# A change to a kernel

A Trainium2 kernel in Tile for eight cores. Each change is traced through the code before it is run; then its result is given, and at the end why.

## The inputs

From the reference program:

~~~python
D_MODEL = 1024
BATCH = 1
SEQ = 512
DEPTH = 1
HEAD_DIM = 64
NSA_HEADS = D_MODEL // (2 * HEAD_DIM)
NSA_KV_GROUPS = max(1, NSA_HEADS // 4)
NSA_HPG = NSA_HEADS // NSA_KV_GROUPS
NSA_CMP_LEN = 32
NSA_CMP_STRIDE = 16
NSA_CMP_HID = 128
NSA_SEL_BLOCK = 64
NSA_SEL_TOP = 16
NSA_WINDOW = 512
NSA_Q_CHUNK = 64
MOBA_HEADS = D_MODEL // (2 * HEAD_DIM)
MOBA_BLOCK = 256
MOBA_TOP = 3
MOBA_Q_CHUNK = 32
N_EXPERTS = 32
TOP_K = 4
D_FF = 1024
SWIGLU_LIMIT = 7.0
SWIGLU_ALPHA = 1.702
MOE_BLOCK = 128
EPS = 1e-6
NEG = -1e30
FORCE_SCORE = 1e4
NSA_W = NSA_HEADS * HEAD_DIM
NSA_KV_W = NSA_KV_GROUPS * HEAD_DIM
MOBA_W = MOBA_HEADS * HEAD_DIM
MIX_W = NSA_W + MOBA_W
IN_WIDTHS = (NSA_W, NSA_KV_W, NSA_KV_W, NSA_KV_W, NSA_KV_W, NSA_KV_W, NSA_KV_W,
             3 * NSA_HEADS, MOBA_W, MOBA_W, MOBA_W)
IN_W = sum(IN_WIDTHS)
kernel_name = 'hybrid_nsa_moba_moe_block'
_gather_blocks = jax.vmap(jax.vmap(lambda blocks, idx: blocks[idx]))
_drawn_inputs = setup_float32
def setup_float32(seed: int = 0) -> dict:
    key = jax.random.key(0)
    ks = jax.random.split(key, 21)
    n = jax.random.normal
    f32 = jnp.float32
    D = D_MODEL
    return {
        'x': n(ks[0], (BATCH, SEQ, D), f32),
        'c': n(ks[1], (BATCH, D), f32),
        'ada_w': n(ks[2], (DEPTH, D, 6 * D), f32) * (0.5 * D ** -0.5),
        'ada_b': n(ks[3], (DEPTH, 6 * D), f32) * 0.01,
        'ln1_g': 1.0 + 0.01 * n(ks[4], (DEPTH, D), f32),
        'ln2_g': 1.0 + 0.01 * n(ks[5], (DEPTH, D), f32),
        'w_in': n(ks[6], (DEPTH, D, IN_W), f32) * D ** -0.5,
        'nsa_q_gain': 1.0 + 0.01 * n(ks[7], (DEPTH, HEAD_DIM), f32),
        'nsa_k_gain': 1.0 + 0.01 * n(ks[8], (DEPTH, HEAD_DIM), f32),
        'nsa_cmp_pos': 0.1 * n(ks[9], (DEPTH, 2, NSA_CMP_LEN, HEAD_DIM), f32),
        'nsa_cmp_w1': n(ks[10], (DEPTH, 2, NSA_CMP_LEN * HEAD_DIM, NSA_CMP_HID), f32) * (NSA_CMP_LEN * HEAD_DIM) ** -0.5,
        'nsa_cmp_w2': n(ks[11], (DEPTH, 2, NSA_CMP_HID, HEAD_DIM), f32) * NSA_CMP_HID ** -0.5,
        'moba_q_gain': 1.0 + 0.01 * n(ks[12], (DEPTH, HEAD_DIM), f32),
        'moba_k_gain': 1.0 + 0.01 * n(ks[13], (DEPTH, HEAD_DIM), f32),
        'w_out': n(ks[14], (DEPTH, MIX_W, D), f32) * MIX_W ** -0.5,
        'router_w': n(ks[15], (DEPTH, D, N_EXPERTS), f32) * D ** -0.5,
        'router_b': 0.01 * n(ks[16], (DEPTH, N_EXPERTS), f32),
        'exp_w1': n(ks[17], (DEPTH, N_EXPERTS, D, 2 * D_FF), f32) * D ** -0.5,
        'exp_b1': 0.01 * n(ks[18], (DEPTH, N_EXPERTS, 2 * D_FF), f32),
        'exp_w2': n(ks[19], (DEPTH, N_EXPERTS, D_FF, D), f32) * D_FF ** -0.5,
        'exp_b2': 0.01 * n(ks[20], (DEPTH, N_EXPERTS, D), f32),
    }
def setup_float32(seed=0):
    import zlib
    import numpy as np
    out = dict(_drawn_inputs(seed))
    spreads = {}
    factors = {'ada_b': 3.58,
     'ln1_g': 8.0,
     'ln2_g': 4.694,
     'nsa_q_gain': 8.0,
     'nsa_k_gain': 8.0,
     'nsa_cmp_pos': 4.675,
     'moba_q_gain': 8.0,
     'moba_k_gain': 8.0,
     'router_b': 4.72,
     'exp_b1': 24.57,
     'exp_b2': 64.0}
    for name, (base, spread) in spreads.items():
        noise = np.random.default_rng([zlib.crc32(name.encode()), seed]).standard_normal(out[name].shape)
        drawn = base * np.exp(spread * noise) if base else spread * noise
        out[name] = jnp.asarray(drawn.astype(out[name].dtype))
    for name, factor in factors.items():
        out[name] = (out[name] * factor).astype(out[name].dtype)
    return out
def setup_inputs():
    return {k: jnp.asarray(v).astype(jnp.bfloat16) for k, v in setup_float32(0).items()}
~~~

## The kernel

This version passes the check below. Parts that the changes do not touch are left out, as marked.

~~~python
import numpy as np
import ml_dtypes
from contextlib import ExitStack
from concourse import bass, mybir
BF = mybir.dt.bfloat16
F32 = mybir.dt.float32
FH = mybir.dt.float16
I32 = mybir.dt.int32
ACT = mybir.ActivationFunctionType
ALU = mybir.AluOpType
AX = mybir.AxisListType
DEP = mybir.DependencyInfo(mybir.DependencyClass.Sync, mybir.DependencyReason.DATA)
GROUP = [list(range(8))]
ALL8 = ("core_a", "core_b", "hbm")
S, D, DFF, NE, EPC = 512, 1024, 1024, 32, 4
NEG = -30000.0
CAP = 128
C_ID, C_MQ, C_TRI, C_IOTA, C_CMQ, C_SEL16, C_SEL = 0, 128, 256, 384, 512, 636, 652
C_N = 908
KA = 3 * 512 + 31
WC = 579
def input_shard_spec():
    return {
        "exp_w1": (None, ALL8, None, None),
        "exp_b1": (None, ALL8, None),
        "exp_w2": (None, ALL8, None, None),
    }
def _consts():
    c = np.zeros((128, C_N), np.float32)
    p = np.arange(128)[:, None]
    f = np.arange(128)[None, :]
    c[:, C_ID:C_ID + 128] = p == f
    c[:, C_MQ:C_MQ + 128] = np.where(f <= p, 0, NEG)
# ... lines 34 to 36 left out
    for i in range(4):
        t = i * 128 + p
        c[:, C_CMQ + 31 * i:C_CMQ + 31 * i + 31] = np.where(16 * n[None, :] + 31 <= t, 0, NEG)
    c[:, C_SEL16:C_SEL16 + 16] = np.arange(16)[None, :] == p % 16
    m = np.arange(64)[None, :]
    for i in range(4):
        c[:, C_SEL + 64 * i:C_SEL + 64 * i + 64] = m == i * 16 + (p % 16)
# ... lines 44 to 62 left out
class Arena:
    def __init__(self, pool, start, size):
        self.pool, self.at, self.end = pool, start, start + size
    def tile(self, shape, dt, name):
        n = mybir.dt.size(dt)
        for s in shape[1:]:
            n *= s
        n = (n + 31) // 32 * 32
        assert self.at + n <= self.end, (name, self.at, n, self.end)
        t = self.pool.tile(shape, dt, name=name, offset=self.at)
        self.at += n
        return t
def kernel(tc, ins, outs):
    nc = tc.nc
    out = outs[0]
    cin = nc.inline_tensor(_consts(), name="kc_consts")
    qa_np, ka_np = _aug()
    qa_in = nc.inline_tensor(qa_np, name="kc_qaug")
    ka_in = nc.inline_tensor(ka_np, name="kc_kaug")
    pid = nc.sync.partition_id()
    pidg = nc.gpsimd.partition_id()
    KB = 1024
    E0 = 24 * KB
    W0 = 80 * KB
    NS = 6
    X0 = 176 * KB
    with ExitStack() as es:
        M = es.enter_context(tc.sbuf_pool(name="M", bufs=1))
        PS = es.enter_context(tc.psum_pool(name="PS", bufs=8))
        nb = [0]
        def bank(shape, dt=F32, name="bk"):
            nb[0] += 1
            return PS.tile(shape, dt, name=f"{name}{nb[0]}", tag="b")
        R0 = Arena(M, 0, E0)
        E = Arena(M, E0, W0 - E0)
        def slot_arena(i, n=1):
            return Arena(M, W0 + 16 * KB * i, 16 * KB * n)
        ident_t = R0.tile([128, 128], BF, "ident_t")
        C = R0.tile([128, C_N], BF, "C")
        ones = R0.tile([128, 128], BF, "ones")
        blk = R0.tile([128, 128], BF, "blk")
        identh = R0.tile([128, 128], FH, "identh")
        identf = R0.tile([128, 128], F32, "identf")
        epsn = {n: R0.tile([128, 1], F32, f"eps{n}") for n in (D, 64)}
        one1 = R0.tile([1, 1], FH, "one1")
        x2p = R0.tile([64, D], F32, "x2p")
        x2T = R0.tile([128, 8, 64], FH, "x2T")
        g2b = R0.tile([128, D], FH, "g2b")
        gown = R0.tile([64, NE + 1], FH, "gown")
        gn_ = R0.tile([64, NE], FH, "gn_")
        rg = R0.tile([128, 4], F32, "rg")
        GoT = R0.tile([NE, 64], FH, "GoT")
        b2s = R0.tile([NE, D], BF, "b2s")
        mod2 = R0.tile([128, 8, 4], FH, "mod2")
        m2r = R0.tile([32, 128], FH, "m2r")
        h2all = [R0.tile([128, 4, D // 2], FH, f"h2all{j}") for j in range(2)]
        gall = R0.tile([128, 4, NE + 1], FH, "gall")
        ge = R0.tile([128, 4, EPC], F32, "ge")
        mk = R0.tile([128, 4, EPC], BF, "mk")
        slot = R0.tile([128, 4, EPC], F32, "slot")
        cnti = R0.tile([1, EPC], I32, "cnti")
        ident = ident_t[:]
        EL = Arena(M, X0, 16 * KB)
        PR = EL.tile([128, 4, D], FH, "PR")
        ada1 = EL.tile([128, 8, 256], BF, "ada1")
        wo = EL.tile([128, D], BF, "wo")
        xown = EL.tile([64, D], BF, "xown")
        win = E.tile([128, 8, WC], BF, "win")
        hT = E.tile([128, 8, S], FH, "hT")
        xt = E.tile([128, 4, D], BF, "xt")
        cw1 = [E.tile([128, 8, 128], BF, f"cw1{c}") for c in range(2)]
        wog = E.tile([128, D], FH, "wog")
        c8 = E.tile([8, 128], BF, "c8")
        cw2 = E.tile([128, 2, 64], BF, "cw2")
        gn = E.tile([3, 128], BF, "gn")
        lng = E.tile([16, 128], BF, "lng")
        posr = E.tile([8, 128], BF, "posr")
        adab = E.tile([1, 768], BF, "adab")
        rw = E.tile([128, 8, NE], BF, "rw")
        rb = E.tile([1, NE], BF, "rb")
        b1r = R0.tile([128, 128], BF, "b1r")
        rwf = E.tile([128, 8, NE], F32, "rwf")
        qTT = E.tile([68, 2 * S], FH, "qTT")
        kTT = E.tile([68, KA], FH, "kTT")
        V = E.tile([128, 4, 195], FH, "V")
        one128 = E.tile([128, 1], F32, "one128")
        gates = E.tile([128, 4, 3], F32, "gates")
        pha = E.tile([128, 8, 64], FH, "pha")
        kcS = E.tile([128, S], FH, "kcS")
        cT = E.tile([128, 8], FH, "cT")
        cf = E.tile([128, 8], F32, "cf")
        ce = E.tile([128, 8], F32, "ce")
        mine1 = E.tile([128, 2], FH, "mine1")
        mine2 = E.tile([128, 4], FH, "mine2")
        mod1 = E.tile([128, 8, 2], FH, "mod1")
        ss = E.tile([128, 4], F32, "ss")
        rs = E.tile([128, 4], F32, "rs")
        lnT = E.tile([128, 16], F32, "lnT")
        gnT = E.tile([128, 3], F32, "gnT")
        posT = E.tile([128, 8], FH, "posT")
        aT = E.tile([128, 8], F32, "aT")
        bT = E.tile([128, 8], F32, "bT")
        A2T = E.tile([128, 8], F32, "A2T")
        cst = E.tile([64, NE], F32, "cst")
        sh2b = E.tile([64, D], FH, "sh2b")
        sh2T = E.tile([128, 8], F32, "sh2T")
        ea = E.at
        h, g = pid, pid // 4
        lh, dh = pid % 4 // 2, pid % 2
        lhg, dhg = pidg % 4 // 2, pidg % 2
        big = []
        def load(dst, src, depth=4, **kw):
            ins_ = nc.sync.dma_start(dst, src, **kw)
            if len(big) >= depth:
                tc.add_manual_dep(ins_.ins, big[-depth].ins.name, DEP, reason="shallow queue")
            big.append(ins_)
        nc.sync.dma_start(c8[:], ins["c"].rearrange("o (k p) -> (o k) p", p=128))
        nc.scalar.dma_start(ident_t[:], cin[:, C_ID:C_ID + 128])
        nc.scalar.dma_start(lng[0:8, :], ins["ln1_g"].rearrange("o (k p) -> (o k) p", p=128))
        nc.scalar.dma_start(lng[8:16, :], ins["ln2_g"].rearrange("o (k p) -> (o k) p", p=128))
        av = ins["ada_w"].rearrange("l (k p) c -> (l p) k c", p=128)
        for k in range(0, 8, 4):
            load(ada1[:, k:k + 4, :], av[:, k:k + 4, bass.ds(pid * 256, 256)])
        nc.gpsimd.dma_start(adab[:, 0:256], ins["ada_b"][:, bass.ds(pidg * 256, 256)])
        nc.gpsimd.dma_start(adab[:, 256:768], ins["ada_b"][:, bass.ds(pidg * 512 + 2048, 512)])
        xv = ins["x"].rearrange("b (i p) d -> (b p) i d", p=128)
        for i in range(4):
            load(xt[:, i, :], xv[:, i, :])
        load(C[:], cin[:, :])
        wv = ins["w_in"].rearrange("l (k p) c -> (l p) k c", p=128)
        cols = [(0, h * 64, 64), (64, h * 64 + 1304, 64), (256, g * 64 + dh * 32 + 512, 32), (288, g * 64 + dh * 32 + 640, 32),
                (320, h * 64 + 1816, 64), (128, g * 64 + 768, 64), (192, g * 64 + 1024, 64), (384, g * 64 + 896, 64), (448, g * 64 + 1152, 64),
                (512, h * 64 + 2328, 64), (576, h * 3 + 1280, 3)]
        def load_cw1():
            for c in range(2):
                cv_ = ins["nsa_cmp_w1"][0, c].rearrange("(h j q e d) n -> q h e d j n", h=2, j=8, q=2, e=2)
                for q in range(2):
                    r = 64 * q + 32 * c
                    load(cw1[c][r:r + 32, :, :], cv_[q, bass.ds(lh, 1), bass.ds(dh, 1)].rearrange("h e d j n -> (h e d) j n"))
        for n_, (dst, src, n) in enumerate(cols):
            if n_ == 5:
                load_cw1()
            load(win[:, :, dst:dst + n], wv[:, :, bass.ds(src, n)], allow_slow_non_contiguous=True)
        pieces = []
        def load_piece():
            n = len(pieces)
            e, part = divmod(n, 3)
            t = slot_arena(n % NS).tile([128, 8, 1024], BF, f"w{n}")
            w1 = ins["exp_w1"][0, e].rearrange("(k p) f -> p k f", p=128)
            w2 = ins["exp_w2"][0, e].rearrange("(k p) f -> p k f", p=128)
            src = (w1[:, :, 0:1024], w1[:, :, 1024:2048], w2)[part]
            if n == 11:
# ... lines 215 to 222 left out
        def late_loads():
            ada2 = late["ada2"] = Arena(M, E0 + 9280 + 8 * KB, 8 * KB).tile([128, 8, 512], BF, "ada2")
            for k in range(0, 8, 2):
                load(ada2[:, k:k + 2, :], av[:, k:k + 2, bass.ds(pid * 512 + 2048, 512)])
            wov = ins["w_out"].rearrange("l (s q p) c -> (l s) q p c", s=2, p=64)
            for s in range(2):
                load(wo[64 * s:64 * s + 64, :], wov[s, bass.ds(pid, 1)].rearrange("q p c -> (q p) c"))
            for _ in range(NS):
                load_piece()
        MAN = {mybir.EngineType.PE, mybir.EngineType.Activation, mybir.EngineType.DVE, mybir.EngineType.Pool}
# ... lines 233 to 247 left out
        for c in range(2):
            for q in range(2):
                r = 64 * q + 32 * (1 - c)
                nc.gpsimd.memset(cw1[c][r:r + 32, :, :], 0.0)
        nc.vector.memset(one128[:], 1.0)
        for r, c, nme in ((0, 0, "nsa_q_gain"), (0, 64, "moba_q_gain"), (1, 0, "nsa_k_gain"), (1, 64, "nsa_k_gain"),
                          (2, 0, "moba_k_gain"), (2, 64, "moba_k_gain")):
            nc.gpsimd.dma_start(gn[r:r + 1, c:c + 64], ins[nme][:, :])
        ea2 = ea + 2 * KB
        assert ea2 + 7 * KB <= W0, ea2
        wt = ones[:].unsqueeze(1).to_broadcast([128, 4, 128])
        pw = bank([128, S], name="pw")
        def warm(n):
            for _ in range(n):
                nc.tensor.matmul(pw[:].rearrange("p (a b) -> p a b", a=4), ones[:], wt, start=True, stop=True)
        def rsq(dst, src, n, p=128):
            nc.scalar.activation(dst, src, ACT.Ln, bias=epsn[n][0:p])
            nc.scalar.activation(dst, dst, ACT.Exp, scale=-0.5)
        warm(6)
        pt = bank([128, 8], BF)
        nc.tensor.transpose(pt[:], c8[:], ident[0:8, 0:8])
# ... lines 269 to 275 left out
        def mod_part(w, off, mine, mod, n, sem):
            pm = bank([128, n])
            for c in range(n):
                for k in range(8):
                    nc.tensor.matmul(pm[:, c:c + 1], w[:, k, 128 * c:128 * c + 128], cT[:, k:k + 1], start=k == 0, stop=False)
                nc.tensor.matmul(pm[:, c:c + 1], adab[0:1, off + 128 * c:off + 128 * c + 128], one1[:], start=False, stop=True)
            nc.vector.tensor_copy(mine[:], pm[:])
            return cc.remote_dma_broadcast_einops(mod[:], mine[:], remote_sem=sem, repeat="R p c -> S p R c")
        warm(2)
        inc_mod1 = mod_part(ada1, 0, mine1, mod1, 2, s_mod1)
        warm(6)
        for c in range(2):
            pv_ = ins["nsa_cmp_pos"][0, c].rearrange("(h j q) d -> q h j d", h=2, q=2)
            for q in range(2):
                r = 64 * q + 32 * c
                nc.gpsimd.dma_start(posr[:, r:r + 32], pv_[q, bass.ds(lhg, 1), :, bass.ds(dhg * 32, 32)].rearrange("h j d -> (h j) d"))
        cc.wait_inc(s_mod1, inc_mod1, acquire=[mod1[:]])
        junk = [hT[:, 2 * b:2 * b + 2, :].rearrange("p a s -> p (a s)") for b in range(2)]
# ... lines 294 to 302 left out
        rsq(rs[:], ss[:], D)
        warm(3)
        dx = [Arena(M, ea2 + KB * 5 + 256 * i, 256).tile([128, 128], FH, f"dx{i}") for i in range(4)]
        for i in range(4):
            nc.vector.tensor_scalar(dx[i][:], identh[:], rs[:, i:i + 1], 32.0, ALU.mult, ALU.mult)
        def ln1_chunk(k):
            ptx = bank([128, S], name="ptx")
            for i in range(4):
                nc.tensor.matmul(ptx[:, 128 * i:128 * i + 128], xt[:, i, 128 * k:128 * k + 128], dx[i][:], start=True, stop=True)
            if k % 2:
                nc.scalar.activation(hT[:, k, :], ptx[:], ACT.Identity, bias=bT[:, k:k + 1], scale=aT[:, k:k + 1])
            else:
                nc.vector.tensor_scalar(hT[:, k, :], ptx[:], aT[:, k:k + 1], bT[:, k:k + 1], ALU.mult, ALU.add)
        nc.gpsimd.dma_start(qTT[64:68, :], qa_in[bass.ds(pidg, 1), :, :].rearrange("o r t -> (o r) t"))
        nc.gpsimd.dma_start(kTT[64:68, :], ka_in[:, :])
        nc.gpsimd.dma_start(cw2[:], ins["nsa_cmp_w2"].rearrange("l c p d -> p (l c) d"))
        vp, ap = nc.vector.partition_id(), nc.scalar.partition_id()
        lv, la = vp % 4 // 2 * 16, ap % 4 // 2 * 16
        W = 495
        qT = [qTT[:, 512 * a:512 * a + 512] for a in range(2)]
        kT = [kTT[:, 512 * a:512 * a + 512] for a in range(3)]
        kTc = kTT[:, 1536:1567]
        class Normed:
            def __init__(self, n, cols, outs_, gi):
                self.outs, self.gi, self.rows, self.cols = outs_, gi, 64 * len(outs_), cols
                self.pz = bank([self.rows, S], name="pz")
                ar = Arena(M, ea2 + 3 * KB * (n % 2), 3 * KB)
                self.sq = ar.tile([self.rows, S], BF, f"sq{n}")
                self.rr = ar.tile([self.rows, S], F32, f"rr{n}")
            def mm(self, k0, k1):
                for k in range(k0, k1):
                    nc.tensor.matmul(self.pz[:], win[:, k, self.cols:self.cols + self.rows], hT[:, k, :], start=k == 0, stop=k == 7)
            def square(self):
                nc.scalar.activation(self.sq[:], self.pz[:], ACT.Square)
            def root(self):
                rows = self.rows
                pss = bank([rows, S], name="pss")
                nc.tensor.matmul(pss[:], blk[0:rows, 0:rows], self.sq[:], start=True, stop=True)
                rsq(self.rr[:], pss[:], 64, rows)
            def scale(self):
                for b, dst in enumerate(self.outs):
                    if dst is None:
                        continue
                    r = slice(64 * b, 64 * b + 64)
                    nc.vector.scalar_tensor_tensor(dst[0:64, :], self.pz[r, :], gnT[r, self.gi:self.gi + 1], self.rr[r, :], ALU.mult, ALU.mult)
        nA = Normed(0, 0, (qT[0], qT[1]), 0)
        for k in range(10):
            if k < 8:
                ln1_chunk(k)
            if k >= 2:
                nA.mm(k - 2, k - 1)
        late_loads()
        pt = bank([128, 3], BF)
        nc.tensor.transpose(pt[:], gn[:], ident[0:3, 0:3])
        pt2 = bank([128, 8], BF)
        nc.tensor.transpose(pt2[:], posr[:], ident[0:8, 0:8])
        nA.square()
        nc.vector.tensor_copy(gnT[:], pt[:])
        nc.vector.tensor_scalar_mul(gnT[:, 1:3], gnT[:, 1:3], 8.0)
        nc.vector.tensor_copy(posT[:], pt2[:])
        nc.vector.tensor_copy(identf[:], ident)
        nC = Normed(1, 256, (None, kT[2]), 2)
        nC.mm(0, 4)
        nA.root()
        nC.mm(4, 8)
        nA.scale()
        nC.square()
        nB = Normed(2, 128, (kT[0], kT[1]), 1)
        nB.mm(0, 3)
        nC.root()
        nB.mm(3, 8)
        pz = nC.pz
        nc.vector.tensor_copy(kcS[0:64, 0:W], pz[0:64, bass.ds(lv, W)])
        nC.scale()
        nc.scalar.copy(kcS[64:128, 0:W], pz[0:64, bass.ds(la + 1, W)])
        nB.square()
        def vproj(i):
            pB = bank([128, 195], name="pB")
            for k in range(8):
                nc.tensor.matmul(pB[:], hT[:, k, 128 * i:128 * i + 128], win[:, k, 384:579], start=k == 0, stop=k == 7)
            nc.scalar.copy(V[:, i, :], pB[:])
        vproj(0)
        ph = [bank([128, 32], name="ph") for _ in range(2)]
        for c in range(2):
            for j in range(8):
                nc.tensor.matmul(ph[c][:, 0:31], cw1[c][:, j, :], kcS[:, 2 * j:2 * j + 481:16], start=j == 0, stop=j == 7)
            for j in range(8):
                nc.tensor.matmul(ph[c][:, 31:32], cw1[c][:, j, :], posT[:, j:j + 1], start=j == 0, stop=j == 7)
        CA = Arena(M, ea2 + 6 * KB, W0 - ea2 - 6 * KB)
        phs = CA.tile([128, 64], FH, "phs")
        for c in range(2):
            nc.vector.tensor_copy(phs[:, 32 * c:32 * c + 32], ph[c][:])
        inc_pha = cc.remote_dma_broadcast_einops(pha[:], phs[:], remote_sem=s_pha, repeat="R p c -> S p R c")
        nc.gpsimd.dma_start(rw[:], ins["router_w"].rearrange("l (k p) e -> (l p) k e", p=128))
        nc.gpsimd.dma_start(rb[:], ins["router_b"][:, :])
        for i in range(4):
            nc.gpsimd.dma_start(xown[16 * i:16 * i + 16, :], ins["x"][0, bass.ds(pidg * 16 + 128 * i, 16), :])
        gf = gates[:]
        m2 = mod2[:].rearrange("p r c -> p (r c)")
        def spread(off, j):
            pb = bank([128, 512], name="pb")
            for k in range(4):
                r = off + 4 * j + k
                nc.tensor.matmul(pb[:, 128 * k:128 * k + 128], identh[0:32, r:r + 1].to_broadcast([32, 128]), m2r[:], start=True, stop=True)
            return slice(512 * j, 512 * j + 512), pb
        AT = Arena(M, ea, 2 * KB)
        oT = AT.tile([128, 4, 128], FH, "oT")
        st = AT.tile([128, 4, 16], F32, "st")
        sd = AT.tile([128, 4, 31], F32, "sd")
        PTR = [ea2 + 4 * KB, ea2 + 5 * KB, E0, E0 + KB]
        Pp = Arena(M, E0 + 9280, 8 * KB).tile([128, 4, D], FH, "Pp")
        vcA = CA.tile([31, 64], FH, "vcA")
        hx = R0.tile([128, 64], F32, "hx")
        gx = R0.tile([128, 2, 31], F32, "gx")
        gu = R0.tile([128, 2, 31], F32, "gu")
        hid = CA.tile([128, 2, 31], FH, "hid")
        kcq = R0.tile([31, 64], F32, "kcq")
        kss = CA.tile([31, 1], F32, "kss")
        kcn = CA.tile([31, 64], FH, "kcn")
        att = ((qT[1], kT[2], 2), (qT[0], kT[0], 0), (qT[0], kT[1], 1))
        items = [(3, 0), (2, 0), (1, 0), (0, 0), (3, 1), (3, 2), (2, 1), None, (2, 2), (1, 1), (1, 2), (0, 1), (0, 2)]
        N = len(items)
        Ps, PTs, pos_, pss_, pts_ = {}, {}, {}, {}, {}
        poT = bank([128, 4, 128], name="poT")
        begun = set()
        def stage_s(n):
            if items[n] is None:
                psc = pss_[n] = bank([128, 4, 31], name="psc")
                nc.tensor.matmul(psc[:].rearrange("p i n -> p (i n)"), ident, C[:, C_CMQ:C_CMQ + 124], start=True, stop=False, skip_group_check=True)
                for i in range(4):
                    nc.tensor.matmul(psc[:, i, :], qT[0][:, 128 * i:128 * i + 128], kTc, start=False, stop=i == 3, skip_group_check=True)
            else:
                i, a = items[n]
                q, k, _ = att[a]
                w = 128 * (i + 1)
                ps = pss_[n] = bank([128, w], name="ps")
                nc.tensor.matmul(ps[:], q[:, 128 * i:128 * i + 128], k[:, 0:w], start=True, stop=False, skip_group_check=True)
                nc.tensor.matmul(ps[:, w - 128:w], ident, C[:, C_MQ:C_MQ + 128], start=False, stop=True, skip_group_check=True)
        def stage_max(n):
            ps = pss_[n]
            if items[n] is None:
                nc.vector.tensor_reduce(st[:, :, 3], ps[:], AX.X, ALU.max)
                nc.vector.tensor_scalar_max(st[:, :, 3], st[:, :, 3], -20000.0)
                nc.vector.tensor_tensor(sd[:], ps[:], st[:, :, 3:4].to_broadcast([128, 4, 31]), ALU.subtract)
            else:
                i, a = items[n]
                nc.vector.tensor_reduce(st[:, i, a:a + 1], ps[:], AX.X, ALU.max, negate=True)
        def stage_exp(n):
            ar = Arena(M, ea2 + KB * (n % 4), KB)
            ps = pss_.pop(n)
            if items[n] is None:
                P = ar.tile([128, 4, 31], FH, f"P{n}")
                nc.scalar.activation(P[:], sd[:], ACT.Exp)
            else:
                i, a = items[n]
                P = ar.tile([128, 128 * (i + 1)], FH, f"P{n}")
                nc.scalar.activation(P[:], ps[:], ACT.Exp, bias=st[:, i, a:a + 1], accum_out=st[:, i, 4 + a:5 + a])
            Ps[n] = P
        def stage_rc(n):
            if items[n] is None:
                nc.vector.tensor_reduce(st[:, :, 7], Ps[n][:], AX.X, ALU.add)
                nc.vector.tensor_scalar_max(st[:, :, 7], st[:, :, 7], 1e-20)
                nc.vector.reciprocal(st[:, :, 11], st[:, :, 7])
                nc.vector.tensor_mul(st[:, :, 11], st[:, :, 11], gates[:, :, 0])
            else:
                i, a = items[n]
                nc.vector.reciprocal(st[:, i, 8 + a:9 + a], st[:, i, 4 + a:5 + a])
        def stage_norm(n):
            P = Ps[n]
            if items[n] is None:
                nc.vector.tensor_mul(P[:], P[:], st[:, :, 11:12].to_broadcast([128, 4, 31]))
            else:
                i, a = items[n]
                rc = st[:, i, 8 + a:9 + a]
                if a:
                    nc.vector.tensor_scalar(P[:], P[:], rc, gates[:, i, a:a + 1], ALU.mult, ALU.mult)
                else:
                    nc.vector.tensor_scalar_mul(P[:], P[:], rc)
        def stage_t(n):
            P = Ps.pop(n)
            rows, w = (31, 512) if items[n] is None else (128, 128 * (items[n][0] + 1))
            ptp = pts_[n] = bank([rows, w], FH, "ptp")
            for j in range(w // 128):
                src = P[:, j, :] if items[n] is None else P[:, 128 * j:128 * j + 128]
                nc.tensor.transpose(ptp[:, 128 * j:128 * j + 128], src, identh[:])
        def stage_copy(n):
            ptp = pts_.pop(n)
            PT = PTs[n] = Arena(M, PTR[n % 4], KB).tile(list(ptp.shape), FH, f"PT{n}")
            if n in DVE_COPY:
                nc.vector.tensor_copy(PT[:], ptp[:])
            else:
                nc.scalar.copy(PT[:], ptp[:])
        def first(rows):
            r = rows not in begun
            begun.add(rows)
            return r
        def stage_pv(n):
            PT = PTs.pop(n)
            if items[n] is None:
                nc.tensor.matmul(poT[0:64, :, :].rearrange("p i t -> p (i t)"), vcA[:], PT[:], start=first(0), stop=True, skip_group_check=True)
                return
            i, a = items[n]
            r = 0 if a else 64
            for j in range(i + 1):
                nc.tensor.matmul(poT[r:r + 64, i, :], V[:, j, 64 * att[a][2]:64 * att[a][2] + 64], PT[:, 128 * j:128 * j + 128], start=first(r), stop=j == i, skip_group_check=True)
        def fin_a(i):
            nc.vector.tensor_copy(oT[:, i, :], poT[:, i, :])
        def fin_b(i):
            for j in range(2):
                sl = slice(512 * j, 512 * j + 512)
                pp = bank([128, 512], name="pp")
                nc.tensor.matmul(pp[:], oT[:, i, :], wog[:, sl], start=True, stop=True)
                if j or i >= 2:
                    nc.scalar.copy(Pp[:, i, sl], pp[:])
                else:
                    nc.vector.tensor_copy(Pp[:, i, sl], pp[:])
            o_sent.append(cc.remote_dma_broadcast_einops(PR[:, i, :], Pp[:, i, :], remote_sem=s_pr, rearrange="R (S t) c -> S (R t) c"))
        def cmp0():
            cc.wait_inc(s_pha, inc_pha, acquire=[pha[:]])
            pg4 = pha[:, bass.ds(pidg // 4 * 4, 4), :]
            for d in range(3):
                nc.gpsimd.tensor_add(hx[:], pg4[:, d + 1, :], pg4[:, 0, :] if d == 0 else hx[:])
            for c in range(2):
                nc.gpsimd.tensor_scalar(gx[:, c, :], hx[:, 32 * c:32 * c + 31], hx[:, 32 * c + 31:32 * c + 32], None, ALU.add)
            nc.gpsimd.tensor_mul(gu[:], gx[:], gx[:])
            nc.gpsimd.tensor_scalar(gu[:], gu[:], 0.044715, 1.0, ALU.mult, ALU.add)
            nc.gpsimd.tensor_mul(gu[:], gu[:], gx[:])
            nc.gpsimd.tensor_scalar(gu[:], gu[:], -2.0 * 0.7978845608028654, 43.0, ALU.mult, ALU.min)
        def cmp1():
            nc.scalar.activation(gu[:], gu[:], ACT.Exp)
            nc.scalar.activation(gu[:], gu[:], ACT.Ln, bias=one128[:])
            nc.scalar.activation(gu[:], gu[:], ACT.Exp, scale=-1.0)
            nc.gpsimd.tensor_mul(hid[:], gu[:], gx[:])
        def cmp2():
            pk = pos_["pk"] = bank([31, 2, 64], name="pk")
            for c in range(2):
                nc.tensor.matmul(pk[:, c, :], hid[:, c, :], cw2[:, c, :], start=True, stop=True)
            nc.scalar.activation(kcq[:], pk[:, 0, :], ACT.Square, accum_out=kss[:])
            rsq(kss[:], kss[:], 64, 31)
            nc.vector.tensor_copy(vcA[:], pk[:, 1, :])
        def cmp3():
            pk = pos_["pk"]
            nc.vector.tensor_scalar_mul(kcn[:], pk[:, 0, :], kss[:])
        def cmp4():
            pkt = bank([64, 31], FH, "pkt")
            nc.tensor.transpose(pkt[:], kcn[:], identh[0:31, 0:31])
            nc.vector.tensor_scalar_mul(kTc[0:64, :], pkt[:], gnT[0:64, 1:2])
        def mod_a():
            cc.wait_inc(s_mod2, pos_["m2"], acquire=[mod2[:]])
            pm2 = bank([32, 128], FH, "pm2")
            nc.tensor.transpose(pm2[:], m2, identh[:])
            nc.vector.tensor_copy(m2r[:], pm2[:])
            nc.gpsimd.tensor_scalar(A2T[:], m2[:, 16:24], 1.0, 32.0, ALU.add, ALU.mult)
            nc.gpsimd.tensor_mul(A2T[:], A2T[:], lnT[:, 8:16])
            nc.gpsimd.tensor_copy(sh2T[:], m2[:, 8:16])
        def mod_b(j):
            sl, pb = spread(0, j)
            nc.vector.tensor_mul(wog[:, sl], pb[:], wo[:, sl])
        def mod_c():
            nc.gpsimd.tensor_copy(rwf[:], rw[:])
            nc.gpsimd.dma_start(b1r[0:64, :], ins["exp_b1"].rearrange("l e (c p) -> (l e c) p", p=128))
            nc.gpsimd.dma_start(b2s[:], ins["exp_b2"].rearrange("l e d -> (l e) d"))
        def mod_d(j):
            sl, pb = spread(8, j)
            (nc.vector.tensor_copy, nc.scalar.copy)[j](sh2b[:, sl], pb[0:64, :])
        def mod_e():
            pcs = bank([64, NE], name="pcs")
            for k in range(8):
                nc.tensor.matmul(pcs[:], sh2T[:, k:k + 1].to_broadcast([128, 64]), rwf[:, k, :], start=k == 0, stop=False)
            nc.tensor.matmul(pcs[:], ones[0:1, 0:64], rb[:], start=False, stop=True)
            nc.vector.tensor_copy(cst[:], pcs[:])
        def mod2_mm(half):
            w = late["ada2"]
            if not half:
                pos_["pm"] = bank([128, 4], name="pm")
            pm = pos_["pm"]
            for c in (2 * half, 2 * half + 1):
                for k in range(8):
                    nc.tensor.matmul(pm[:, c:c + 1], w[:, k, 128 * c:128 * c + 128], cT[:, k:k + 1], start=k == 0, stop=False)
                nc.tensor.matmul(pm[:, c:c + 1], adab[0:1, 256 + 128 * c:384 + 128 * c], one1[:], start=False, stop=True)
            if half:
                nc.vector.tensor_copy(mine2[:], pm[:])
                pos_["m2"] = cc.remote_dma_broadcast_einops(mod2[:], mine2[:], remote_sem=s_mod2, repeat="R p c -> S p R c")
        def gate_exp():
            nc.gpsimd.tensor_scalar(gf, V[:, :, 192:195], -1.0, 80.0, ALU.mult, ALU.min)
            nc.scalar.activation(gf, gf, ACT.Exp)
            nc.vector.tensor_scalar_add(gf, gf, 1.0)
            nc.vector.reciprocal(gf, gf)
        DVE_COPY = {9, 10, 11, 12}
        c_step = {items[n]: n + 5 for n in range(N)}
        extra = {0: [cmp0, lambda: vproj(1)], 1: [nB.root, lambda: vproj(2)], 2: [nB.scale, lambda: vproj(3)], 3: [cmp1, lambda: mod2_mm(0)],
                 4: [lambda: mod2_mm(1), gate_exp, cmp2], 5: [cmp3], 6: [cmp4], 9: [mod_a], 10: [lambda: mod_b(0), mod_c], 11: [lambda: mod_b(1)]}
        free = 0
        for i in (3, 2, 1, 0):
            s0 = max(free, c_step[(i, 2)], c_step[None])
            for d, f in enumerate((fin_a, fin_b)):
                extra.setdefault(s0 + d, []).append(lambda i=i, f=f: f(i))
            free = s0 + 1
        o_sent = []
        def at(f, n):
            if 0 <= n < N:
                f(n)
        for n in range(max(max(extra), N + 5) + 1):
            at(stage_s, n)
            at(stage_max, n - 1)
            at(stage_rc, n - 2)
            at(stage_t, n - 3)
            at(stage_copy, n - 4)
            at(stage_exp, n - 1)
            at(stage_norm, n - 2)
            at(stage_pv, n - 5)
            warm((0, 0, 1, 1, 1, 2, 2, 2, 1)[n] if n < 9 else 1)
            for f in extra.get(n, []):
                f()
        L = Arena(M, E0, 9280 + 8 * KB)
        x2a = L.tile([128, 8, 64], F32, "x2a")
        h2x = L.tile([64, D], FH, "h2x")
        sq2 = L.tile([128, 8, 64], BF, "sq2")
        x2h = L.tile([128, 8, 64], FH, "x2h")
        r2 = L.tile([64, 1], F32, "r2")
        lg = L.tile([64, NE], F32, "lg")
        m8 = L.tile([64, 8], F32, "m8")
        nm = L.tile([64, 1], F32, "nm")
        ex = L.tile([64, NE], F32, "ex")
        gs = L.tile([64, 1], F32, "gs")
        px2 = [bank([128, 4, 64], name="px2") for _ in range(2)]
        for k in range(8):
            nc.tensor.matmul(px2[k // 4][:, k % 4, :], xown[:, 128 * k:128 * k + 128], ident[0:64, 0:64], start=k % 4 == 0, stop=False, skip_group_check=True)
        mod_d(0)
        mod_d(1)
        mod_e()
        warm(10)
        cc.wait_inc(s_pr, sum(o_sent), acquire=[PR[:]])
        for i in (3, 2, 1, 0):
# ... lines 637 to 641 left out
        for b in (1, 0):
            nc.vector.tensor_mul(x2a[:, kh[b], :], px2[b][:], A2T[:, kh[b]].unsqueeze(2).to_broadcast([128, 4, 64]))
        warm(3)
        pss = bank([64, 1], name="pss2")
        for k in range(8):
            nc.tensor.matmul(pss[:], sq2[:, k, :], ones[:, 0:1], start=k == 0, stop=k == 7)
        rsq(r2[:], pss[:], D, 64)
        pl = bank([64, NE], name="pl")
        for n, k in enumerate((4, 5, 6, 7, 0, 1, 2, 3)):
            nc.tensor.matmul(pl[:], x2a[:, k, :], rwf[:, k, :], start=n == 0, stop=n == 7)
        nc.scalar.copy(x2h[:], x2a[:])
        warm(1)
        pts = []
        for j in range(2):
# ... lines 656 to 663 left out
        for b in range(2):
            nc.scalar.copy(x2T[:, kh[b], :], px2[b][:])
        def h2_half(j):
            nc.vector.scalar_tensor_tensor(h2x[:, 512 * j:512 * j + 512], pts[j][:].rearrange("p k n -> p (k n)"), r2[:],
                                           sh2b[:, 512 * j:512 * j + 512], ALU.mult, ALU.add)
# ... lines 669 to 677 left out
        for j in range(2):
            sl, pb = spread(24, j)
            nc.scalar.copy(g2b[:, sl], pb[:])
        px = bank([64, 8, 128], FH, name="pt3")
        for k in range(8):
            nc.tensor.transpose(px[:, k, :], x2T[:, k, :], identh[:])
        warm(3)
        cc.wait_inc(s_g, inc_g, acquire=[gall[:]])
        nc.scalar.preload_act_table_set("silu_and_others")
        E = Arena(M, E0, W0 - E0)
        XT = E.tile([128, EPC, 8, 128], BF, "XT")
        YT = E.tile([128, 8, 128], FH, "YT")
        GT = E.tile([128, EPC, 4, 128], FH, "GT")
        Y = E.tile([128, EPC, D], FH, "Y")
        us = [E.tile([128, 2, 8, 128], F32, f"u{b}") for b in range(2)]
        sg = E.tile([128, 8, 128], F32, "sg")
        hhs = [E.tile([128, 8, 128], BF, f"hh{b}") for b in range(2)]
        sel = E.tile([128, EPC, 4, 128], BF, "sel")
        selg = E.tile([128, 4, 128], FH, "selg")
        own = gall[:, :, bass.ds(vp * 4, 4)]
        nc.vector.tensor_scalar(mk[:], own, 0.0, None, ALU.is_gt)
        pp = bank([128, 5, EPC], name="rank")
        for i in (4, 0, 1, 2, 3):
# ... lines 701 to 707 left out
        def shapes(e):
            for eng in (nc.tensor, nc.vector):
                n = eng.value_load(cnti[0:1, e:e + 1], min_val=1, max_val=CAP)
                r0, r1 = eng.shape_register(2 * e), eng.shape_register(2 * e + 1)
                if eng is nc.tensor:
                    eng.move_shape([r0, r1], [[(1, n)], [(0, n)]])
                    sh_pe[e], sh_bc[e] = r0, r1
                else:
                    eng.move_shape([r0], [[(1, n), (128, 4)]])
                    sh_ve[e] = r0
        def make_sel(e):
            for i in range(4):
                nc.vector.tensor_scalar(sel[:, e, i, :], C[:, C_IOTA:C_IOTA + 128], slot[:, i, e:e + 1], None, ALU.is_equal)
        def gather(e):
            for q in range(2):
                if e == 0:
                    cc.wait_inc(s_h2[q], inc_h2[q], acquire=[h2all[q][:]])
                px = bank([128, 4, 128], name="pxd")
                for kk in range(4):
                    k = 4 * q + kk
                    for i in range(4):
                        nc.tensor.matmul(px[:, kk, :].shape_from_register(sh_pe[e]), h2all[q][:, i, 128 * kk:128 * kk + 128],
                                         sel[:, e, i, :].shape_from_register(sh_pe[e]), start=i == 0, stop=i == 3)
                nc.vector.tensor_copy(XT[:, e, 4 * q:4 * q + 4, :].shape_from_register(sh_ve[e]), px[:].shape_from_register(sh_ve[e]))
        def make_gt(e):
            for i in range(4):
                nc.gpsimd.tensor_scalar(selg[:, i, :], sel[:, e, i, :], ge[:, i, e:e + 1], None, ALU.mult)
            pg = bank([128, 512], FH, "pg")
            for i in range(4):
                nc.tensor.transpose(pg[:, 128 * i:128 * i + 128], selg[:, i, :], identh[:])
            nc.scalar.copy(GT[:, e, :, :].rearrange("p i t -> p (i t)"), pg[:])
        def up(e, s):
            u, hh, w = us[e % 2], hhs[e % 2], pieces[3 * e + s]
            for m4 in range(2):
                mr = slice(4 * m4, 4 * m4 + 4)
                pu = bank([128, 4, 128], name="pu")
                for mm in range(4):
# ... lines 745 to 749 left out
                    nc.tensor.matmul(o, b1r[:], C[:, C_ID + c:C_ID + c + 128].shape_from_register(sh_bc[e]), start=False, stop=True)
                src, dst = pu[:].shape_from_register(sh_ve[e]), u[:, s, mr, :].shape_from_register(sh_ve[e])
                if s == 0:
                    nc.vector.tensor_scalar(dst, src, 7.0, None, ALU.min)
                    nc.scalar.activation(sg[:, mr, :], u[:, 0, mr, :], ACT.Silu, scale=1.702)
                else:
                    nc.vector.tensor_scalar(dst, src, 7.0, -7.0, ALU.min, ALU.max)
                    nc.vector.scalar_tensor_tensor(hh[:, mr, :], u[:, 1, mr, :], 1.0, sg[:, mr, :], ALU.add, ALU.mult)
            return hh
        def down(e, hh, sl):
            n = sl.stop - sl.start
            py = bank([128, n], name="py")
            for k in range(8):
                nc.tensor.matmul(py[:], hh[:, k, :], pieces[3 * e + 2][:, k, sl], start=k == 0, stop=k == 7)
            nc.vector.tensor_mul(Y[:, e, sl], py[:], g2b[:, sl])
        def down_t(e, hh):
            w = pieces[3 * e + 2]
            for m4 in range(2):
                py = bank([128, 4, 128], name="pyt")
                for mm in range(4):
                    m = 4 * m4 + mm
                    for k in range(8):
                        nc.tensor.matmul(py[:, mm, :].shape_from_register(sh_pe[e]), w[:, k, 128 * m:128 * m + 128],
                                         hh[:, k, :].shape_from_register(sh_pe[e]), start=k == 0, stop=k == 7)
                nc.vector.tensor_copy(YT[:, 4 * m4:4 * m4 + 4, :].shape_from_register(sh_ve[e]), py[:].shape_from_register(sh_ve[e]))
        def turn(e):
            pt = bank([128, D], FH, name="pty")
            for m in range(8):
                nc.tensor.transpose(pt[:, 128 * m:128 * m + 128], YT[:, m, :], identh[:])
            for j in range(2):
                sl = slice(512 * j, 512 * j + 512)
                nc.vector.tensor_mul(Y[:, e, sl], pt[:, sl], g2b[:, sl])
        def pre_combine():
            TA = slot_arena(0, 2)
            Pacc = TA.tile([128, 4, D], FH, "Pacc")
            for j in range(2):
                sl = slice(512 * j, 512 * j + 512)
                for i in range(4):
                    pf = bank([128, 512], name="pf")
                    for f in range(3):
                        nc.tensor.matmul(pf[:], GT[:, f, i, :], Y[:, f, sl], start=f == 0, stop=f == 2)
                    nc.scalar.copy(Pacc[:, i, sl], pf[:])
            return TA, Pacc
        make_sel(0)
        shapes(0)
        pob = []
        pgo = bank([NE, 64], FH, name="pgo")
        nc.tensor.transpose(pgo[:], gn_[:], identh[0:64, 0:64])
        nc.vector.tensor_copy(GoT[:], pgo[:])
        for j in range(2):
            po = bank([64, 512], name="pob")
            nc.tensor.matmul(po[:], GoT[:], b2s[:, 512 * j:512 * j + 512], start=True, stop=True)
            pob.append(po)
        warm(2)
        for b in range(2):
            nc.gpsimd.memset(us[b][:], 0.0)
        nc.gpsimd.memset(sg[:], 0.0)
        nc.gpsimd.memset(YT[:], 0.0)
        gather(0)
        for j in range(2):
            sl = slice(512 * j, 512 * j + 512)
            nc.vector.tensor_mul(x2p[:, sl], pob[j][:], g2b[0:64, sl])
            nc.vector.tensor_add(x2p[:, sl], x2p[:, sl], px[:, 4 * j:4 * j + 4, :].rearrange("p k n -> p (k n)"))
        col.close()
        XA = Arena(M, X0, 16 * KB)
        NQ, CW = 4, 256
        PR2 = [XA.tile([128, 4, CW], FH, f"PR2{j}") for j in range(NQ)]
        allo = [XA.tile([128, 4, CW], BF, f"allo{j}") for j in range(NQ)]
        cc = col.enter_context(tc.collective(replica_groups=GROUP, shared_outs=[t[:] for t in PR2 + allo], sems=2 * NQ))
        nc.vector.reciprocal(rg[:], gall[:, :, NE])
        nc.vector.tensor_scalar_mul(rg[:], rg[:], 1.0 / 1.702)
# ... lines 821 to 838 left out
        P2 = [TA.tile([128, 4, CW], FH, f"P2{j}") for j in range(NQ)]
        fin = [TA.tile([64, CW], BF, f"fin{j}") for j in range(NQ)]
# ... lines 841 to 843 left out
        def down_chunk(j):
            sl = slice(CW * j, CW * j + CW)
            pf[j] = [bank([128, 2, CW], name="pfl") for _ in range(2)]
            for i in (2, 3):
                nc.tensor.matmul(pf[j][1][:, i % 2, :], identh[:], Pacc[:, i, sl], start=i == 2, stop=False, skip_group_check=True)
            down(3, hh, sl)
        def partial(j):
            sl = slice(CW * j, CW * j + CW)
            for i in range(4):
                nc.tensor.matmul(pf[j][i // 2][:, i % 2, :], GT[:, 3, i, :], Y[:, 3, sl], start=i == 0, stop=True, skip_group_check=True)
            nc.vector.tensor_add(P2[j][:, 0:2, :], pf[j][0][:], Pacc[:, 0:2, sl])
            nc.scalar.copy(P2[j][:, 2:4, :], pf[j][1][:])
            incs[j] = cc.remote_dma_broadcast_einops(PR2[j][:], P2[j][:], remote_sem=cc.sems[2 * j], rearrange="R (S t) i c -> S (R t) i c")
        def reduce_chunk(j):
            sl = slice(CW * j, CW * j + CW)
            cc.wait_inc(cc.sems[2 * j], incs[j], acquire=[PR2[j][:]])
            po = bank([64, CW], name="pored")
            for i in range(4):
                nc.tensor.matmul(po[:], C[:, C_SEL + 64 * i:C_SEL + 64 * i + 64], PR2[j][:, i, :], start=i == 0, stop=i == 3)
            nc.vector.tensor_add(fin[j][:], po[:], x2p[:, sl])
            incs[4 + j] = cc.remote_dma_broadcast_einops(allo[j][:], fin[j][:], remote_sem=cc.sems[2 * j + 1], repeat="R (i t) c -> S (R t) i c", sizes={"i": 4})
        def store(j):
            cc.wait_inc(cc.sems[2 * j + 1], incs[4 + j], acquire=[allo[j][:]])
            nc.sync.dma_start(ov[:, :, CW * j:CW * j + CW], allo[j][:])
# ... lines 868 to 873 left out
~~~

## The check

Each version is built for the chip and then run in the instruction-level simulator with its race detector on. The run must end, and the outputs must be finite and agree with the reference within bounds. A version can fail by a data race, a semaphore race, a deadlock, NaN or inf, wrong values, a read of memory that it has not written, or a refusal by the build. The simulator fills memory that was never written with NaN and refuses most reads of bytes that still belong to an earlier tile. Tile gives a tile its slot at its first write; tiles of one tag take their slots in the order in which the code first writes them, while other ready work may be reordered; a deadlock over slots is found when the kernel is built. The race detector takes semaphore waits and drains, with what follows from them, as order. Queue order serves between TensorE's matmuls and transposes, except in the row-tile case below; on another engine it does not order a compute instruction's write after an earlier compute instruction's read, whatever the distance. It also counts as data races, when nothing orders them, two engines on one PSUM bank and 32-partition quadrant, reads included; two matmuls from different row tiles of one tiling mode into one bank and quadrant; and two Pool instructions in which different Q7 cores both read or both write the same 16 partitions, the cores being counted from each operand's start partition. A wait on an engine's compute instruction covers its earlier compute instructions. Most reads of SBUF or PSUM bytes last written under another tensor's name are refused, padding included.

## Change 1, to the kernel above

~~~diff
--- before.py
+++ after.py
@@ -339,10 +339,9 @@
                 pss = bank([rows, S], name="pss")
                 nc.tensor.matmul(pss[:], blk[0:rows, 0:rows], self.sq[:], start=True, stop=True)
                 rsq(self.rr[:], pss[:], 64, rows)
-            def scale(self):
-                for b, dst in enumerate(self.outs):
-                    if dst is None:
-                        continue
+            def scale(self, *bs):
+                for b in bs:
+                    dst = self.outs[b]
                     r = slice(64 * b, 64 * b + 64)
                     nc.vector.scalar_tensor_tensor(dst[0:64, :], self.pz[r, :], gnT[r, self.gi:self.gi + 1], self.rr[r, :], ALU.mult, ALU.mult)
         nA = Normed(0, 0, (qT[0], qT[1]), 0)
@@ -365,16 +364,16 @@
         nC.mm(0, 4)
         nA.root()
         nC.mm(4, 8)
-        nA.scale()
+        nA.scale(1)
         nC.square()
-        nB = Normed(2, 128, (kT[0], kT[1]), 1)
+        nB = Normed(3, 128, (kT[0], kT[1]), 1)
         nB.mm(0, 3)
         nC.root()
         nB.mm(3, 8)
         pz = nC.pz
         nc.vector.tensor_copy(kcS[0:64, 0:W], pz[0:64, bass.ds(lv, W)])
-        nC.scale()
-        nc.scalar.copy(kcS[64:128, 0:W], pz[0:64, bass.ds(la + 1, W)])
+        nc.vector.tensor_copy(kcS[64:128, 0:W], pz[0:64, bass.ds(lv + 1, W)])
+        nC.scale(1)
         nB.square()
         def vproj(i):
             pB = bank([128, 195], name="pB")
@@ -393,10 +392,7 @@
         for c in range(2):
             nc.vector.tensor_copy(phs[:, 32 * c:32 * c + 32], ph[c][:])
         inc_pha = cc.remote_dma_broadcast_einops(pha[:], phs[:], remote_sem=s_pha, repeat="R p c -> S p R c")
-        nc.gpsimd.dma_start(rw[:], ins["router_w"].rearrange("l (k p) e -> (l p) k e", p=128))
-        nc.gpsimd.dma_start(rb[:], ins["router_b"][:, :])
-        for i in range(4):
-            nc.gpsimd.dma_start(xown[16 * i:16 * i + 16, :], ins["x"][0, bass.ds(pidg * 16 + 128 * i, 16), :])
+        nB.root()
         gf = gates[:]
         m2 = mod2[:].rearrange("p r c -> p (r c)")
         def spread(off, j):
@@ -420,7 +416,7 @@
         kss = CA.tile([31, 1], F32, "kss")
         kcn = CA.tile([31, 64], FH, "kcn")
         att = ((qT[1], kT[2], 2), (qT[0], kT[0], 0), (qT[0], kT[1], 1))
-        items = [(3, 0), (2, 0), (1, 0), (0, 0), (3, 1), (3, 2), (2, 1), None, (2, 2), (1, 1), (1, 2), (0, 1), (0, 2)]
+        items = [(3, 0), (2, 0), (1, 0), (0, 0), (3, 1), (3, 2), (2, 1), (2, 2), None, (1, 1), (1, 2), (0, 1), (0, 2)]
         N = len(items)
         Ps, PTs, pos_, pss_, pts_ = {}, {}, {}, {}, {}
         poT = bank([128, 4, 128], name="poT")
@@ -528,6 +524,8 @@
             nc.gpsimd.tensor_scalar(gu[:], gu[:], 0.044715, 1.0, ALU.mult, ALU.add)
             nc.gpsimd.tensor_mul(gu[:], gu[:], gx[:])
             nc.gpsimd.tensor_scalar(gu[:], gu[:], -2.0 * 0.7978845608028654, 43.0, ALU.mult, ALU.min)
+            nc.gpsimd.dma_start(rw[:], ins["router_w"].rearrange("l (k p) e -> (l p) k e", p=128))
+            nc.gpsimd.dma_start(rb[:], ins["router_b"][:, :])
         def cmp1():
             nc.scalar.activation(gu[:], gu[:], ACT.Exp)
             nc.scalar.activation(gu[:], gu[:], ACT.Ln, bias=one128[:])
@@ -560,6 +558,8 @@
             nc.vector.tensor_mul(wog[:, sl], pb[:], wo[:, sl])
         def mod_c():
             nc.gpsimd.tensor_copy(rwf[:], rw[:])
+            for i in range(4):
+                nc.gpsimd.dma_start(xown[16 * i:16 * i + 16, :], ins["x"][0, bass.ds(pidg * 16 + 128 * i, 16), :])
             nc.gpsimd.dma_start(b1r[0:64, :], ins["exp_b1"].rearrange("l e (c p) -> (l e c) p", p=128))
             nc.gpsimd.dma_start(b2s[:], ins["exp_b2"].rearrange("l e d -> (l e) d"))
         def mod_d(j):
@@ -590,8 +590,9 @@
             nc.vector.reciprocal(gf, gf)
         DVE_COPY = {9, 10, 11, 12}
         c_step = {items[n]: n + 5 for n in range(N)}
-        extra = {0: [cmp0, lambda: vproj(1)], 1: [nB.root, lambda: vproj(2)], 2: [nB.scale, lambda: vproj(3)], 3: [cmp1, lambda: mod2_mm(0)],
-                 4: [lambda: mod2_mm(1), gate_exp, cmp2], 5: [cmp3], 6: [cmp4], 9: [mod_a], 10: [lambda: mod_b(0), mod_c], 11: [lambda: mod_b(1)]}
+        extra = {0: [cmp0, lambda: vproj(1)], 1: [lambda: nA.scale(0), lambda: vproj(2)], 2: [lambda: nB.scale(0), lambda: vproj(3)],
+                 3: [lambda: nB.scale(1), cmp1, lambda: mod2_mm(0)],
+                 4: [lambda: mod2_mm(1), gate_exp], 5: [cmp2], 6: [cmp3], 7: [cmp4], 9: [mod_a], 10: [lambda: mod_b(0), mod_c], 11: [lambda: mod_b(1)]}
         free = 0
         for i in (3, 2, 1, 0):
             s0 = max(free, c_step[(i, 2)], c_step[None])
@@ -800,7 +801,6 @@
             po = bank([64, 512], name="pob")
             nc.tensor.matmul(po[:], GoT[:], b2s[:, 512 * j:512 * j + 512], start=True, stop=True)
             pob.append(po)
-        warm(2)
         for b in range(2):
             nc.gpsimd.memset(us[b][:], 0.0)
         nc.gpsimd.memset(sg[:], 0.0)
~~~

### Trace

1. Hunks in order.
 - `scale(self, *bs)`: each call handles only the listed halves; touches `pz`, `gnT`, `rr` and the outputs.
 - `nA.scale(1)` replaces `nA.scale()`. `Normed(2, ...)` becomes `Normed(3, ...)`, which moves `sq`/`rr` of nB. The second `kcS` copy goes from ScalarE to VectorE with `lv + 1`. `nC.scale(1)` now follows it.
 - Six Pool DMAs (`rw`, `rb`, four `xown`) leave this place; `nB.root()` enters it.
 - `items`: `None` moves from index 7 to 8 and `(2, 2)` to 7.
 - `cmp0` gains the `rw`, `rb` DMAs; `mod_c` gains the `xown` DMAs.
 - `extra`: `nA.scale(0)` at 1, `nB.scale(0)` at 2, `nB.scale(1)` at 3, `cmp2`/`cmp3`/`cmp4` at 5/6/7.
 - `warm(2)` before the memsets is removed.

2. Are all normalised outputs still written? nA has `(qT[0], qT[1])`: half 1 early, half 0 at trip 1. nC has `(None, kT[2])`: only half 1 is asked for, so the removed `None` test is not needed. nB has `(kT[0], kT[1])`: halves 0 and 1 at trips 2 and 3. First readers: items 0 to 3 have a=0, hence `qT[1]` and `kT[2]`, both written before the loop. Item 4 `(3, 1)` reads `qT[0]`, `kT[0]` in `stage_s(4)` at trip 4; item 5 `(3, 2)` reads `kT[1]` at trip 5. Every writer comes earlier in the code, so Tile records a true dependency.

3. Scratch bytes, the riskiest part: `rr0` now lives into trip 1. `Normed` uses `ea2 + 3 * KB * (n % 2)`. nA (n=0): `sq0` at ea2+0..1K (512 x 2 bytes), `rr0` at +1K..3K. nC (n=1): `sq1` +3K..4K, `rr1` +4K..6K. nB (n=3): the same bytes as nC. With the old 2 it would have fallen on `rr0`; with 3 it does not.
 Does nB overwrite live data of nC? `nB.square()` writes `sq3` after `nC.root()`, whose matmul is the last reader of `sq1`. `nB.root()` writes `rr3` after `nC.scale(1)`, the last reader of `rr1`. Both orders hold in the code, and Tile adds the waits.

4. Do the attention tiles take `rr0` or `rr3` too early? `stage_exp(n)` puts P at ea2 + 1K*(n%4). Trip 1: `stage_exp(0)` writes P0 at +0..1K, exactly over `sq0`, whose reader `nA.root()` is past. It stops where `rr0` starts. At the end of trip 1 `nA.scale(0)` reads `rr0` rows 0 to 63. Trip 2: `stage_exp(1)` writes P1 at +1K..2K. Trip 3: P2 at +2K..3K. Both follow. Trip 4: P3 at +3K..4K over `sq3`, read by `nB.root()` before the loop. `PTR[0]` is +4K: PT0 is written by `stage_copy(0)` at trip 4, and `rr3` is last read by `nB.scale(1)` at trip 3. PT1 at +5K comes at trip 5. PT2 at `E0` comes at trip 6 over `win`, last read by `vproj(3)` at trip 2. No read meets foreign bytes.

5. PSUM slots: nA.pz and nB.pz now overlap the loop. Does the count in code order exceed 8?
 - Before the loop: pw, nA, nC, nB and nC's pss make 5. After `nC.scale(1)` nC goes; pw, nA, nB with two `ph` make 5; `nB.root` makes 4.
 - Trip 0: pw, nA, nB, ps0, pB: 5.
 - Trip 1: ps1 gives 5; `stage_exp(0)` frees ps0, `nA.scale(0)` frees nA, pB gives 4.
 - Trip 3: pw, nB, ps2, ps3, ptp0: 5, then nB goes and pm enters.
 - Trip 4: pw, pm, ps3, ps4, ptp0, ptp1: 6.
 - Trip 5: poT at `stage_pv(0)`, pk at `cmp2`, with pw, ps5, ptp2: 5.
 - Trip 6: pw, poT, pk, ps5, ps6, ptp2, ptp3: 7, the maximum here; pk leaves with `cmp3`.
 - Trip 7: pw, poT, ps6, ps7, ptp3, ptp4: 6, later pkt with fewer others.
 Later trips carry pw, poT, two score banks, two transposes and at most one spread, or fin_b's `pp` pair. The bound of 8 holds, and no first write waits on a release that is later in the code and depends on it.

6. The compressed branch at index 8. `stage_s(8)` runs at trip 8 and needs `kTc`; rows 0:64 come from `cmp4` at trip 7, rows 64:68 from the `ka_in` DMA. `vcA` from `cmp2` (trip 5) is read by `stage_pv(8)` at trip 13. `hid` comes from `cmp1` at trip 3. `kss` and `pk` go from `cmp2` to `cmp3` in order. `gates` is finished at trip 4; `stage_rc(8)` reads it at trip 10 and `stage_norm(4)` at trip 6. P8 at ea2+0 reuses P4's bytes, whose `stage_t(4)` is at trip 7, before `stage_exp(8)` at trip 9. PT8 at +4K follows PT4, read by `stage_pv(4)` at trip 9; `stage_copy(8)` is at trip 12.

7. Does the reordering harm the accumulation in `poT`? `first(0)` is taken by item 0, `first(64)` by item 4. The Trainium skill's PSUM page says `first_mm` clears the bits of the bank on the quadrants written; rows 0:64 and 64:128 are different quadrants, so each clear spares the other half. The compressed matmul at trip 13 comes after items 0 to 3 on rows 0:64 and accumulates on written columns, as index 7 would.
 Finish steps: `c_step[None]` = 13, `(3,2)` 10, `(2,2)` 12, `(1,2)` 15, `(0,2)` 17. `fin_a` falls at 13, 14, 15, 17 for i = 3, 2, 1, 0, each after that trip's `stage_pv`. The last `fin_b` is at 18, within `range(19)`. `wog` is complete at trip 11, the first `fin_b` at 14.

8. The moved copy: `nc.vector.tensor_copy(kcS[64:128, 0:W], pz[0:64, bass.ds(lv + 1, W)])`. `lv` comes from `vp`, the Vector engine's own id, so the register is on the right engine. Largest end: 16 + 1 + 495 = 512, inside the bank. A PSUM read and an SBUF fp16 write are legal for VectorE. Input starts at partition 0, output at 64: `scale(1)` already shifts 64 to 0 on this engine, and there is one input, so the two-SBUF-input hang condition of the Trainium skill's VectorE page cannot apply. The `ph` matmuls read at most column 14 + 480 = 494, which is written. `la` becomes unused, with no consumer.

9. In `scale`, could the pair `gnT[r]`, `rr[r]` start in different quadrants? Both use the same `r`, and `pz` is in PSUM. Closed.

10. Moved DMAs. `rw` is read by `tensor_copy(rwf[:], rw[:])` in `mod_c` at trip 10, `rb` in `mod_e` after the loop; both writers are now at trip 0. `xown` is written at trip 10 and first read by the `px2` matmuls after the loop. Four copies of 16 rows fill its 64 rows. `EL` sums to 8+4+2+2 = 16 KiB, so `xown` shares no byte with `PR`, `ada1` or `wo`. The offsets use `pidg`, the Pool id, on the Pool queue. Tile waits on DMA completion for each reader.

11. The removed `warm(2)` wrote only `pw`, which nobody reads for its value; no wait belongs to data there. The hidden lines are not needed for any of these points.

12. Forecast weighing. No fault was found on the printed lines. The riskiest new access is `nA.scale(0)` reading `rr0` after the loop has begun; it is closed by `Normed(3, ...)` together with P1 being written only in trip 2's `at(stage_exp, n - 1)`. The second is the longer life of nA.pz, closed by a peak of 7 of 8 banks. The version should pass.

Verdict before the run: it passes the check (chance of passing: 88 in 100).

### Result

The version passed the check.

## Why change 1 passed

A near version deadlocked:

~~~text
concourse.bass_interp.DeadlockException: Deadlock detected!
Tile P1_583 (needed by I-584, InstActivation from kernel.py::455) is waiting for a slot of tag 'offset=75456 bytes=768 bufs=1 align_bytes=32' of pool 'M' (bufs=1); live tiles on the bytes of that tag's free slots: rr2_454.
Tile ps34_636 (needed by I-637, InstMatmult from kernel.py::435) is waiting for a slot of tag 'b' of pool 'PS' (bufs=8); all of that tag's slots are held by pB30_588, pm33_617, ps27_561, ps29_578, ps31_598, ptp32_603, pw1_227, pz18_452.
[cut]
~~~

From that version to this one:

~~~diff
--- before.py
+++ after.py
@@ -367,5 +367,5 @@
         nA.scale(1)
         nC.square()
-        nB = Normed(2, 128, (kT[0], kT[1]), 1)
+        nB = Normed(3, 128, (kT[0], kT[1]), 1)
         nB.mm(0, 3)
         nC.root()
~~~

The tightest place is the scratch that `Normed` keeps alive into the loop. The message puts P1 at offset 75456, and P1 is placed at `ea2 + KB * (n % 4)`, so ea2 is 74432. P1 is item (2, 0): 384 fp16 columns, 768 bytes.

With `Normed(2, ...)`, `rr2` takes ea2+1K to +3K, which covers P1. P1's first write, `stage_exp(1)` in trip 2, precedes both remaining readers of `rr2` in the code: `nB.scale(0)`, later in trip 2, and `nB.scale(1)` in trip 3. The message names exactly this: P1 waits while `rr2_454` is live. The eight banks then fill: `ps27` is item 1's score tile, which P1 reads, and `pz18` is nB's.

With `Normed(3, ...)`, `rr3` lies at +4K to +6K. Its first contender, PT0, is written by `stage_copy(0)` in trip 4, after `nB.scale(1)`. `rr0` stays at +1K to +3K, but `nA.scale(0)` reads it in trip 1, before P1.

The rule, from the code and the message, is that P1 cannot take bytes whose tile is still live. What kept nB's last scaling from running is not printed; one possible hold is the Vector queue, where `stage_rc(1)`, which needs P1's accumulated sum, precedes `nB.scale(1)` in the code.

On a chip. No chip run of this version is shown, and a pass in the simulator leaves that open.

The trace in hindsight. The forecast was right. Steps 3 and 4 decided it: they recount the bytes of `rr0`, `rr3`, P0 to P3 and PT0, and the near run confirms that region as the risk. Step 7 is false in two details, though its conclusion holds. `r = 0 if a else 64` gives items 0 to 3 rows 64:128, so `first(64)` falls to item 0 and `first(0)` to item 4. The compressed matmul on rows 0:64 therefore follows items 4 to 7, which wrote only the columns of i = 3 and 2: it adds there, and overwrites on the columns of i = 1 and 0, where the bits are still clear and where the later items then add. Step 3 compared the old index only with `rr0`; the message names P1 against `rr2`, a second collision on the same bytes that the step did not mention. Step 5's counts recompute, with a peak of 7 in trip 6; they follow code order, while the near run held all 8 banks once P1 was stuck. The pass settles the slot and bank doubts of steps 4 and 5 for this build. Step 11 sets the left-out lines aside.

To carry over. When a change delays the last reader of hand-placed scratch into a loop, compare its byte range with every loop tile, and require each overlapping tile's first write to come after that reader in the code, or that reader not to depend on that write, directly or through work ahead of it in its queue.
